# A change to a kernel

A Trainium2 kernel in raw Bass. Each change is traced through the code before it is run; then its result is given, and at the end why.

## The inputs

From the reference program:

~~~python
D_MODEL = 1024
BATCH = 1
SEQ = 1024
DEPTH = 1
GRID_W = 64
CTX_LEN = 256
HEAD_DIM = 64
A_HEADS = 8
A_KV_HEADS = 2
A_WINDOW = 128
A_BLOCK = 128
B_HEADS = 8
NA_MAX_KH = 8
NA_KW = 16
NA_ROW_BLOCK = 2
A_WIDTH = A_HEADS * HEAD_DIM
A_KV_WIDTH = A_KV_HEADS * HEAD_DIM
B_WIDTH = B_HEADS * HEAD_DIM
MIX_WIDTH = A_WIDTH + B_WIDTH
IN_COLS = A_WIDTH + 2 * A_KV_WIDTH + 3 * B_WIDTH
FFN_HIDDEN = -(-8 * D_MODEL // (3 * 256)) * 256
N_MOD = 6
ROPE_BASE = 10000.0
EPS = 1e-6
CHUNK = 64
N_MIXERS = 4
GLA_HEADS = 4
GLA_DK = (D_MODEL // 2) // GLA_HEADS
GLA_DV = D_MODEL // GLA_HEADS
GLA_GATE_RANK = 16
GLA_TAU = 16.0
GLA_IN = 2 * GLA_HEADS * GLA_DK + 2 * GLA_HEADS * GLA_DV + GLA_GATE_RANK
POOL_WINDOWS = (2, 4, 8, 16)
POOL_GROUPS = len(POOL_WINDOWS)
POOL_GW = D_MODEL // POOL_GROUPS
SSD_DINNER = 2 * D_MODEL
SSD_HEADDIM = 64
SSD_HEADS = SSD_DINNER // SSD_HEADDIM
SSD_GROUPS = 4
SSD_HPG = SSD_HEADS // SSD_GROUPS
SSD_STATE = 128
SSD_CONV = 4
SB_HEADS = 16
def setup_inputs(seed=0):
    out = dict(first_inputs(seed))
    for name, value in second_inputs(seed + 1).items():
        if name != "x":
            out[name + "_2"] = value
    return out
def setup_inputs(seed=0):
    import zlib
    import numpy as np
    out = dict(_drawn_inputs(seed))
    spreads = {}
    factors = {'norm1_g': 3.813,
     'qn_a': 8.0,
     'kn_a': 8.0,
     'sink_a': 8.0,
     'qn_b': 8.0,
     'kn_b': 8.0,
     'rpb_b': 8.0,
     'on_a': 3.027,
     'on_b': 3.03,
     'ffn_norm_w_2': 4.519,
     'final_norm_w_2': 2.851,
     'gla_norm_w_2': 5.305,
     'ffn_conv_b_2': 4.504}
    for name, (base, spread) in spreads.items():
        noise = np.random.default_rng([zlib.crc32(name.encode()), seed]).standard_normal(out[name].shape)
        drawn = base * np.exp(spread * noise) if base else spread * noise
        out[name] = __import__('jax').numpy.asarray(drawn.astype(out[name].dtype))
    for name, factor in factors.items():
        out[name] = (out[name] * factor).astype(out[name].dtype)
    return out
~~~

## The kernel

This version passes the check below. Parts that the changes do not touch are left out, as marked.

~~~python
from contextlib import ExitStack
import numpy as np
import concourse.bass as bass
from concourse import mybir
F = mybir.dt.float32
R = mybir.dt.float32r
BF = mybir.dt.bfloat16
ALU = mybir.AluOpType
ACT = mybir.ActivationFunctionType
AX = mybir.AxisListType.X
KB = 1024
BIG = 1.0e30
# ... lines 13 to 23 left out
FIRST_BLOCKS = [(0, 0), (1, 0), (2, 0), (0, 1), (1, 1), (2, 1), (3, 0), (3, 1)]
NF = len(FIRST_BLOCKS)
ORDER = (1, 5, 2, 6, 7, 3, 4)
PART = {1: "b11", 2: "b21", 6: "t2", 7: "t3", 5: "t1", 3: "b22", 4: "t4"}
PROD = [None] * NF + [(q, p) for q in range(2, NPAIR) for p in ORDER]
AT = {_p: _t for _t, _p in enumerate(PROD)}
NP = len(PROD)
# ... lines 31 to 33 left out
NB = NP + len(DOWN)
RING = 6
PHYS = {"f1": (4, 5, 0, 2, 1, 3), "f2": (4, 5, 1, 3, 0, 2)}
# ... lines 37 to 41 left out
def down_at(g, m):
    return NP + 8 * g + m
def last_load_use(r):
    if r < 4:
        return FIRST_BLOCKS.index((r, 1))
    if r < NSLAB:
        return AT[r // 2, 4 if r % 2 else 3]
    return NP + r - NSLAB
# ... lines 50 to 52 left out
    def mark(self, event):
        self.n += 1
        assert self.at.setdefault(event, self.n) == self.n, event
        return self.sem, 1
# ... lines 57 to 65 left out
class Slots:
    def __init__(self, n):
        self.n, self.i, self.of, self.back, self.held = n, 0, {}, [[] for _ in range(n)], None
    def take(self, e, name, *back):
# ... lines 70 to 73 left out
        for signal, event in self.back[j]:
            e.wait_ge(*signal(event))
# ... lines 76 to 133 left out
def build(nc, T, out):
# ... lines 135 to 157 left out
    AH = o
# ... lines 159 to 161 left out
    V = U + 64
# ... lines 163 to 224 left out
    fh = [at(f"fh{j}", V + 60 * KB + 4 * KB * j if j < 6 else AH + 4 * KB * (j - 6), [128, 1024], R) for j in range(8)]
    fl = [at(f"fl{j}", V + 84 * KB + 4 * KB * j if j < 6 else AH + 4 * KB * (j - 4), [128, 1024], R) for j in range(8)]
    ff = [at(f"ff{j}", V + 84 * KB + 4 * KB * j if j < 6 else AH + 4 * KB * (j - 4), [128, 1024], F) for j in range(8)]
# ... lines 228 to 250 left out
    with ExitStack() as ctx:
        S = [ctx.enter_context(nc.psum_tensor(f"S{i}", [128, 1024], F)) for i in range(3)]
# ... lines 253 to 255 left out
        def signal(name):
            signals.append(Signal(sem(name)))
            return signals[-1]
        def landing(name, n, per=1):
            return Landing([sem(f"{name}{i}") for i in range(n)], per)
        l_const, l_crow, l_cs, l_cb, l_sink = (landing("l_" + n, 1, k) for n, k in
                                               (("const", 3), ("crow", 2), ("cs", 1), ("cb", 1), ("sink", 1)))
        l_x, l_raw, l_mod, l_mr, l_bias = (landing("l_" + n, k) for n, k in
                                           (("x", 8), ("raw", 3), ("mod", 4), ("mr", 3), ("bias", 2)))
        s_head = [sem("l_head0"), sem("l_head1")]
        l_xt, l_spill, l_w2, l_out = landing("l_xt", 8), landing("l_spill", 1, 8), landing("l_w2", 1), landing("l_out", 1, 8)
        l_rf, l_hid, l_hl = landing("l_rf", 4), landing("l_hid", 2), landing("l_hl", 8)
        l_keep = landing("l_keep", 8)
        w_hi, w_lo = signal("w_hi"), signal("w_lo")
        made, summed, turned = signal("made"), signal("summed"), signal("turned")
        mod_made, l_turn = signal("mod_made"), landing("l_turn", 1, 8)
        scored, weighed, joined, swung = signal("scored"), signal("weighed"), signal("joined"), signal("swung")
        gated, held_g, kv_made, o_made = signal("gated"), signal("held_g"), signal("kv_made"), signal("o_made")
        a_set, a_sq, a_ln, a_rs, a_aff = (signal("a_" + n) for n in ("set", "sq", "ln", "rs", "aff"))
        a_vv, a_k, a_exp, a_pt, a_out, a_col = (signal("a_" + n) for n in ("vv", "k", "exp", "pt", "out", "col"))
        a_sink, a_osq, a_hh, a_act = (signal("a_" + n) for n in ("sink", "osq", "hh", "act"))
        a_gate, a_gd, a_v, a_q, a_o, a_gsq = (signal("a_" + n) for n in ("gate", "gd", "v", "q", "o", "gsq"))
        a_ub, a_tap, a_y = signal("a_ub"), signal("a_tap"), signal("a_y")
        d_mod, d_mv, d_xr, d_hh, d_hl, d_ev = (signal("d_" + n) for n in ("mod", "mv", "xr", "hh", "hl", "ev"))
        d_nrm, d_rp, d_set, d_ot, d_nm, d_pl = (signal("d_" + n) for n in ("nrm", "rp", "set", "ot", "nm", "pl"))
# ... lines 281 to 287 stand in the diff
        SL, ML, BANK = Slots(3), Slots(2), {}
        def wslot(f, n):
            return PHYS[f][n % RING]
        def block_src(f, n):
            if n >= NP:
                r = NSLAB + n - NP
                return rf[r % 4][:, 0:128 * DNG[DOWN[n - NP][0]]]
            if n < NF:
                s, half = FIRST_BLOCKS[n]
                return rf[s][:, HALF[half]]
            q, p = PROD[n]
            a, b = rf[2 * q % 4], rf[(2 * q + 1) % 4]
            return {1: a[:, 0:512], 2: a[:, 512:1024], 6: a[:, 0:512], 7: b[:, 0:512], 5: s1t[:, q % 2, :],
                    3: a[:, 512:1024], 4: b[:, 512:1024]}[p]
        def block_ready(f, n):
            if n >= NP:
                return l_rf(load_index(f, NSLAB + n - NP))
            if n < NF:
                return l_rf(load_index(f, FIRST_BLOCKS[n][0]))
            q, p = PROD[n]
            return d_s((f, q, p)) if p in (6, 7, 5, 3) else l_rf(load_index(f, 2 * q + (p == 4)))
        def mod_landing(m):
            return (l_mod, m) if m < 4 else (l_rf, m - 4)
        def l_row(n):
            landed, i = mod_landing(n)
            return landed(i)
        def load_index(f, r):
# ... lines 315 to 320 stand in the diff
        def given_up(f, t):
            q, p = PROD[t]
            return {1: [(a_cp, (f, q))], 5: [(d_u, (f, q, 5))], 2: [(d_c, (f, q, 11))], 6: [(d_u, (f, q, 6))],
                    7: [(d_c, (f, q, 22)), (d_u, (f, q, 7))], 3: [(d_c, (f, q, 12))], 4: [(d_c, (f, q, 21))]}[p]
        def part_src(part, j):
            return xt[:, j + 4 * (part[1] == "2"), HALF[part[2] == "2"]]
        def row_free(f, s):
            if f == "f2":
                return a_ub(("f2", s))
            return a_act(("f1", s)) if s < 2 else d_mul(("f1", 1, s - 2))
        def turned_out(k, half):
            return S[SL.of["turn"]][:, HALF[half]] if k == 0 else M[ML.of["turn", k, half]][:, :]
        def unit_rs(u):
            return rsl if u == NU - 1 else rsq if u > VALUES else rs
        def unit_tile(u):
            kind, m, rope = UNITS[u]
            if kind == "q":
                return (qa if rope else qb)[:, m, :], 1024
            return (ka[:, :] if rope else kb[:, m, :]), 1280
        def tensor_program(e):
            def step(w, name, kt, mm, k, j, hi, lo, jc=None, cx=None, each=None, parts=(0, 1, 2)):
                for n in parts:
                    wt, x = ((wh, hi), (wl, hi), (wh, lo))[n]
                    if n == 2 and each is not None:
                        each(k)
# ... lines 346 to 428 left out
            def mod_block(m):
                e.wait_ge(*l_hl(m))
# ... lines 431 to 624 left out
            def part_event(f, part, j, lo):
                if not lo:
                    return a_th((f, part, j))
# ... lines 628 to 668 left out
            def ffn(f, dn):
                first_rows(f)
                for t in range(NF, NP):
                    q, p = PROD[t]
                    o, part = quarter(q, p), PART[p]
                    if t < NF + 6:
                        e.wait_ge(*row_free(f, t % 6 // 2))
                    else:
                        for signal_, event in given_up(f, t - 6):
                            e.wait_ge(*signal_(event))
                    e.wait_ge(*w_hi((f, t)))
                    e.wait_ge(*w_lo((f, t)))
                    hi, lo = wbh[wslot(f, t)], wbl[wslot(f, t)]
                    for k in range(4):
                        if q == 2 and part[0] == "t":
                            e.wait_ge(*part_event(f, part, k, False))
                        e.matmul(o, hi[:, k, :], th[part][:, k, :], start=k == 0, stop=False)
                        e.matmul(o, lo[:, k, :], th[part][:, k, :], start=False, stop=False)
                        if q == 2 and part[0] == "t":
                            e.wait_ge(*part_event(f, part, k, True))
                        i = e.matmul(o, hi[:, k, :], tl[part][:, k, :], start=False, stop=k == 3)
                    i.then_inc(*made.mark((f, t)))
                SL.back = [[x for t in range(NP - 6, NP) if t % 6 // 2 == i for x in given_up(f, t)] for i in range(3)]
                SL.i = 2
                def down(g, m, j, k, halves=(0, 1)):
                    t, a = down_at(g, m), GROUP.index(g) + k
                    hi, lo = wbh[wslot(f, t)], wbl[wslot(f, t)]
                    if k == 0:
# ... lines 697 to 703 stand in the diff
                        first, last = k == 0 and n_ == 0, k == DNG[g] - 1 and n_ == 2
                        for r in halves:
                            i = e.matmul(S[j][:, HALF[r]], wt[:, k, :], x[:, HALF[r]], start=first, stop=last)
                    if k == DNG[g] - 1:
                        i.then_inc(*made.mark((f, t) if 1 in halves else ("half", (f, t))))
                js = [SL.take(e, (f, down_at(0, m)), (d_res, (f, down_at(0, m)))) for m in range(2)]
                for k in range(DNG[0]):
                    for m in range(2):
                        down(0, m, js[m], k)
                for g, m in DOWN[2:]:
                    t = down_at(g, m)
                    final = g == len(DNG) - 1
                    j = SL.take(e, (f, t), (d_res, res_event((f, t), m, final)))
                    for halves in ((0,), (1,)) if final and m == 7 else ((0, 1),):
                        for k in range(DNG[g]):
                            down(g, m, j, k, halves)
            def hi_lo(tag):
                return (lambda k: a_hh((tag, k))), (lambda k: p_hl((tag, k)) if k % 2 else d_hl((tag, k)))
            ffn("f1", "d1")
            sum_squares("nm")
            def turn_kv(w):
                kind, m = PLAN[w]
                n = w - FIRST["gv"]
                j = SL.take(e, ("turn", w), (d_kd, m) if kind == "gk" else (a_v, m))
                e.wait_ge(*d_gt(w))
# ... lines 729 to 828 left out
            ffn("f2", "d2")
            sum_squares("out")
        def scalar_program(e):
            def split_hi(w):
# ... lines 833 to 836 left out
                if w in (FIRST["gl"], FIRST["gl"] + 1):
                    e.wait_ge(*made(("f1", NB - 1)))
# ... lines 839 to 842 left out
                e.activation(flat(wh[:, w % 2, :, :])[:, 0:n], raw[:, w % 3, 0:n], ACT.Copy).then_inc(*w_hi.mark(w))
            e.wait_ge(*l_const(0))
            e.activation(csl[:, :], csl[:, :], ACT.Silu).then_inc(*a_set.mark("csl"))
            e.activation(idb[:, :], ID, ACT.Copy)
            e.activation(mlb[:, :], cst[:, C_ML:C_ML + 128], ACT.Copy)
            e.activation(mrb[:, :], cst[:, C_MR:C_MR + 128], ACT.Copy).then_inc(*a_set.mark("masks"))
# ... lines 849 to 864 left out
            for k in range(8):
# ... lines 866 to 871 left out
                e.activation(hh[:, k, :], xk[:, 0:1024], ACT.Copy).then_inc(*a_hh.mark(("in", k)))
                e.wait_ge(*a_aff(("c", k)))
                e.activation(hch[:, k, :], xk[:, 1024:1280], ACT.Copy).then_inc(*a_hh.mark(("inc", k)))
            def unit_norm(u):
                kind, m, rope = UNITS[u]
                j = SL.of["sum", u]
                if kind == "v":
# ... lines 879 to 882 left out
                    e.activation(vv[:, 0:8, c:c + 128], S[j][:, :].rearrange("p (a b) -> p a b", b=128), ACT.Copy)
                    e.activation(vv[:, 8:10, c:c + 128], M[jc][:, 0:256].rearrange("p (a b) -> p a b", b=128), ACT.Copy).then_inc(*a_vv.mark(u))
# ... lines 885 to 914 left out
            for s in range(2, NU):
                if s == NU - 1:
                    e.wait_ge(*made(NU - 2))
                    e.wait_ge(*p_rope(ROPED))
                    e.activation(qs[0][0:64, :], qa[0:64, 0, :], ACT.Copy).then_inc(*a_k.mark(("q", 0)))
                    e.activation(kh[0][0:64, :], ka[0:64, :], ACT.Copy).then_inc(*a_k.mark(("k", 0)))
# ... lines 921 to 923 left out
                if s == VALUES:
                    e.wait_ge(*a_vv(VALUES - 1))
                    e.wait_ge(*p_rope(ROPED))
                    for n in range(2):
                        e.activation(vh[:, n, :, 0:64], vv[:, :, 64 * n:64 * n + 64], ACT.Copy).then_inc(*a_k.mark(("v", n)))
            e.wait_ge(*l_sink(0))
            e.activation(snk[:, 8:16], snk[:, 0:8], ACT.Copy, scale=-1.0).then_inc(*a_set.mark("sink"))
# ... lines 931 to 948 left out
            for i in range(NI + 5):
# ... lines 950 to 955 left out
                if 2 <= i < NI + 2:
                    k0, L = ITEMS[i - 2][5:]
                    nt = (256 + L + 127) // 128
                    for half in range(1 + LAST_HALF[i - 2]):
# ... lines 960 to 965 left out
                        e.activation(flat(pt[:, i % 2, 0, 4 * half:4 * half + x, :]), src, ACT.Copy).then_inc(*a_pt.mark((i - 2, half)))
                if i < NI:
# ... lines 968 to 972 left out
                    if b >= 6 and n < 7:
                        g = 8 + HEADS[n + 1][1]
                        e.activation(S[i % 2][:, 640:641], snk[:, g:g + 1], ACT.Copy).then_inc(*a_col.mark((n + 1, i % 2)))
                    e.activation(pp[:, i % 3, 0:w], S[i % 2][:, 0:w], ACT.Exp, bias=nmx[:, c:c + 1], scale=-1.0,
                                 accum_out=den[:, c:c + 1]).then_inc(*a_exp.mark(i))
                    if i == 0:
                        e.wait_ge(*summed(NU - 1))
                        e.activation(rsl[:, :], S[SL.of["sum", NU - 1]][:, :], ACT.Copy).then_inc(*a_ln.mark(NU - 1))
                if i >= 5:
# ... lines 982 to 985 left out
                    e.activation((oa if kind == "a" else ob)[:, b, 64 * h:64 * h + 64], S[i % 2][:, 960:1024],
                                 ACT.Copy).then_inc(*a_out.mark(i - 5))
# ... lines 988 to 1006 left out
            def turn_out(k):
                g = vec[:, V_ONA + k:V_ONA + k + 1]
                for half in range(2):
                    e.wait_ge(*turned(("out", k, half)))
                    e.activation(hh[:, k, HALF[half]], turned_out(k, half), ACT.Copy, scale=g).then_inc(*a_hh.mark(("out", k, half)))
# ... lines 1012 to 1033 left out
            def normed(tag):
                rstd(tag, rs2)
                for c, r in enumerate(HALF):
                    e.wait_ge(*d_y((tag, 0, c)))
                    e.activation(hh[:, 0, r], tt_[:, TT[tag, 0], r], ACT.Copy).then_inc(*a_hh.mark((tag, 0) if c else (tag, 0, 0)))
                for k in range(1, 8):
                    e.wait_ge(*d_y((tag, k)))
                    e.activation(hh[:, k, :], tt_[:, TT[tag, k], :], ACT.Copy).then_inc(*a_hh.mark((tag, k)))
# ... lines 1042 to 1052 left out
            def block_hi(f, w0, n):
                if n >= NB:
                    return
                e.wait_ge(*block_ready(f, n))
                if n >= RING:
                    e.wait_ge(*made((f, n - RING)))
                elif n >= 2:
                    e.wait_ge(*made(w0 + (6 if n < 4 else 7)))
                x = block_src(f, n)
                e.activation(flat(wbh[wslot(f, n)][:, :, :])[:, 0:x.shape[1]], x, ACT.Copy).then_inc(*w_hi.mark((f, n)))
            def ending(f, w0, tag, res):
                for m in range(8):
# ... lines 1065 to 1067 left out
                    if m in (3, 6):
                        block_hi(f, w0, (m - 3) // 3)
                    if m == 6:
                        block_hi(f, w0, 2)
                        block_hi(f, w0, 3)
            def part_hi(f, part, j):
# ... lines 1074 to 1078 left out
                e.activation(th[part][:, j, :], src, ACT.Copy).then_inc(*a_th.mark((f, part, j)))
            def keep(f, t):
                q, p = PROD[t]
                e.wait_ge(*made((f, t)))
                if q >= 4:
                    e.wait_ge(*d_u((f, q - 2, 6)))
                    e.wait_ge(*d_c((f, q - 2, 11)))
                e.activation(cp1[:, q % 2, :], quarter(q, p), ACT.Copy).then_inc(*a_cp.mark((f, q)))
            def gate(q, c):
                s, r = c // 10 - 1, HALF[c % 10 - 1]
                e.wait_ge(*d_c(("f1", q, c)))
                e.activation(sg[:, s, r], sg[:, s, r], ACT.Silu).then_inc(*a_act.mark(("f1", q, c)))
# ... lines 1091 to 1097 left out
                    e.wait_ge(*(l_hid(NHID + n - 24) if q % 2 else d_mul(("f2", q - 1, s))))
                e.activation(buf[:, s, :], ub[:, 2 * (q % 2) + s, 2:1026], ACT.Identity, scale=vec[:, V_CW + 88 + n:V_CW + 89 + n],
                             bias=vec[:, V_CB + n:V_CB + n + 1]).then_inc(*a_tap.mark(("f2", q, s)))
            def gate_row(q, s):
                if q % 2 == 0:
                    e.wait_ge(*d_tap(("f2", q, s, 1)))
                    e.activation(tg[:, s, :], tg[:, s, :], ACT.Silu).then_inc(*a_act.mark(("f2", q, s)))
            def after(f, w0, t):
                q, p = PROD[t]
                if p == 1:
                    keep(f, t)
                if t < NP - 2:
                    block_hi(f, w0, t + RING)
                if f == "f1" and q % 2 == 0:
                    if p == 6:
                        gate(q, 11)
                    elif p == 3:
                        gate(q, 22)
                    elif p == 4:
                        gate(q, 12)
                        gate(q, 21)
                if f == "f2":
                    if p == 3:
                        tap(q, 0)
                    elif p == 4:
# ... lines 1123 to 1128 stand in the diff
                    e.wait_ge(*d_y((tag, 0, c)))
                    if shift is not None:
                        e.activation(xt[:, 0, r], xt[:, 0, r], ACT.Identity, bias=shift[:, 0:1]).then_inc(*a_shift.mark(0 if c else (0, 0)))
                        e.wait_ge(*a_shift(0 if c else (0, 0)))
                    part_hi(f, ("b11", "b12")[c], 0)
                block_hi(f, w0, 4)
                block_hi(f, w0, 5)
                for k in range(1, 8):
                    e.wait_ge(*d_y((tag, k)))
                    if shift is not None:
                        e.activation(xt[:, k, :], xt[:, k, :], ACT.Identity, bias=shift[:, k:k + 1]).then_inc(*a_shift.mark(k))
                        e.wait_ge(*a_shift(k))
                    for part in ("b11", "b12") if k < 4 else ("b21", "b22"):
                        part_hi(f, part, k % 4)
                for part in ("t1", "t3", "t4"):
                    for j in range(4):
                        part_hi(f, part, j)
                    if part == "t1":
                        for n in range(6, 9):
                            block_hi(f, w0, n)
                e.wait_ge(*p_tl((f, "b22", 3)))
                e.wait_ge(*d_t((f, "t4", 3)))
                if f == "f2":
                    e.wait_ge(*d_set("ub"))
                for s in range(3):
                    n = FIRST_BLOCKS.index((s, 1))
                    e.wait_ge(*made((f, n)))
                    if f == "f2":
                        e.activation(ub[:, s, 2:1026], S[s][:, :], ACT.Copy).then_inc(*a_ub.mark((f, s)))
                    elif s < 2:
                        e.activation(sg[:, s, :], S[s][:, :], ACT.Silu).then_inc(*a_act.mark((f, s)))
                    block_hi(f, w0, 9 + s)
                    if s == 0:
                        for j in range(4):
                            part_hi(f, "t2", j)
                block_hi(f, w0, 12)
                if f == "f2":
                    tap(0, 0)
                    tap(0, 1)
                    e.wait_ge(*made((f, FIRST_BLOCKS.index((3, 1)))))
                    for h in range(2):
                        e.activation(ub[:, 3, 2 + 512 * h:514 + 512 * h], M[h][:, :], ACT.Copy).then_inc(*a_ub.mark((f, 3, h)))
# ... lines 1171 to 1181 stand in the diff
                    t = down_at(g, m)
                    block_hi(f, w0, t + RING)
                    if g == len(DNG) - 1:
                        square(out_tag, m, (f, t))
                        if out_tag == "out" and m < 7:
                            e.wait_ge(*a_sq((out_tag, m)))
                            e.activation(xt[:, m, :], xt[:, m, :], ACT.Copy, scale=vec[:, V_FIN + m:V_FIN + m + 1]).then_inc(*a_y.mark((out_tag, m)))
            ending("f1", w0, "n2", "out")
            ffn("f1", w0, "n2", mv[:, M_MOD + 24:M_MOD + 32], "nm")
            split_hi(FIRST["gl"])
            split_hi(FIRST["gl"] + 1)
            normed("nm")
            def turn_kv(w):
                kind, m = PLAN[w]
                if kind == "gv":
                    e.wait_ge(*turned(w))
                    if m == 0:
                        e.wait_ge(*l_spill(0))
                    e.activation(vo[:, m // 2, :, 128 * (m % 2):128 * (m % 2) + 128],
                                 S[SL.of["turn", w]][:, :].rearrange("p (a b) -> p a b", b=128), ACT.Copy).then_inc(*a_v.mark(m))
            jd, jg = SL.of["decay"], ML.of["ends"]
            Z, Dm = S[jd][:, 0:512], S[jd][:, 512:1024]
            def decay(i):
                e.wait_ge(*gated(i))
                e.activation(ge[:, :], Z, ACT.Abs).then_inc(*a_gate.mark(("abs", i)))
# ... lines 1207 to 1242 left out
            def read_out():
                h, c = lag.pop(0)
                if c % 8 == 7:
# ... lines 1246 to 1249 left out
                    e.activation(go_[:, h % 2, :, x:x + 512], S[SL.of["o", h, c // 8]][:, :].rearrange("p (a b) -> p a b", b=512),
                                 ACT.Copy).then_inc(*a_o.mark((h, c // 8)))
# ... lines 1252 to 1263 left out
            for m in range(4):
# ... lines 1265 to 1268 left out
                e.activation(gq[:, m, :], S[SL.of[w]][:, :], ACT.Copy, scale=float(128 ** -0.5)).then_inc(*a_q.mark(m))
            def form(k):
# ... lines 1271 to 1273 left out
                e.activation(hh[:, k, :], vo_part(k), ACT.Copy).then_inc(*a_hh.mark(("go", k)))
# ... lines 1275 to 1293 left out
        def vector_program(e):
# ... lines 1295 to 1483 left out
            def weight_sums(f, q, parts):
                a, b = rf[2 * q % 4], rf[(2 * q + 1) % 4]
                a11, a12, a21, a22 = a[:, 0:512], a[:, 512:1024], b[:, 0:512], b[:, 512:1024]
                for p in parts:
                    if p == 5:
                        e.wait_ge(*l_rf(load_index(f, 2 * q)))
                        e.wait_ge(*l_rf(load_index(f, 2 * q + 1)))
                        if q >= 4:
                            e.wait_ge(*w_lo((f, AT[q - 2, 5])))
                        i = e.tensor_tensor(s1t[:, q % 2, :], a21, a22, ALU.add)
                    elif p == 7:
                        e.wait_ge(*d_s((f, q, 5)))
                        i = e.tensor_tensor(a21, a11, a21, ALU.subtract)
                    elif p == 6:
                        e.wait_ge(*d_s((f, q, 7)))
                        e.wait_ge(*w_lo((f, AT[q, 1])))
                        i = e.tensor_tensor(a11, s1t[:, q % 2, :], a11, ALU.subtract)
                    else:
                        e.wait_ge(*d_s((f, q, 6)))
                        e.wait_ge(*w_lo((f, AT[q, 2])))
                        i = e.tensor_tensor(a12, a12, a11, ALU.subtract)
                    i.then_inc(*d_s.mark((f, q, p)))
# ... lines 1506 to 1547 left out
            def part_sums(f, tag, gain, shifted):
# ... lines 1549 to 1558 left out
                def ready(k):
                    e.wait_ge(*(a_shift(k) if shifted else d_y((tag, k) if k else (tag, 0, 1))))
                for k in range(4):
                    scaled(k)
                for j in range(4):
                    ready(j)
                    e.tensor_tensor(tf["t1"][:, j, :], xt[:, j, 512:1024], xt[:, j, 0:512], ALU.subtract).then_inc(*d_t.mark((f, "t1", j)))
                for k in range(4, 8):
                    scaled(k)
                for j in range(4):
                    a0, a1, b0, b1 = (xt[:, k, r] for k in (j, j + 4) for r in HALF)
                    ready(j + 4)
                    e.tensor_tensor(tf["t3"][:, j, :], b1, a1, ALU.subtract).then_inc(*d_t.mark((f, "t3", j)))
                    e.wait_ge(*d_t((f, "t3", j)))
                    e.tensor_tensor(tf["t2"][:, j, :], tf["t3"][:, j, :], a0, ALU.add).then_inc(*d_t.mark((f, "t2", j)))
                    e.wait_ge(*d_t((f, "t2", j)))
                    e.tensor_tensor(tf["t4"][:, j, :], b0, tf["t2"][:, j, :], ALU.subtract).then_inc(*d_t.mark((f, "t4", j)))
            def third_lo(f, part):
                for j in range(4):
                    e.wait_ge(*a_th((f, part, j)))
                    e.tensor_tensor(tl[part][:, j, :], tf[part][:, j, :], th[part][:, j, :].bitcast(F),
                                    ALU.subtract).then_inc(*d_tl.mark((f, part, j)))
            def quarter_sum(f, t):
                q, p = PROD[t]
                if p in (1, 5):
                    return
                s = q % 2
                e.wait_ge(*made((f, t)))
                if p == 2:
# ... lines 1588 to 1593 stand in the diff
                    e.wait_ge(*d_u((f, q, 6)))
                    e.tensor_tensor(cu4[:, s, :], cu2[:, s, :], quarter(q, 5), ALU.add).then_inc(*d_u.mark((f, q, 5)))
                elif p == 7:
                    e.wait_ge(*d_u((f, q, 5)))
                    e.tensor_tensor(quarter_dst(f, q, 22), cu4[:, s, :], quarter(q, 7), ALU.add).then_inc(*d_c.mark((f, q, 22)))
                    e.tensor_tensor(cu2[:, s, :], cu2[:, s, :], quarter(q, 7), ALU.add).then_inc(*d_u.mark((f, q, 7)))
                elif p == 3:
                    e.tensor_tensor(quarter_dst(f, q, 12), cu4[:, s, :], quarter(q, 3), ALU.add).then_inc(*d_c.mark((f, q, 12)))
                else:
                    e.wait_ge(*d_u((f, q, 7)))
                    e.tensor_tensor(quarter_dst(f, q, 21), cu2[:, s, :], quarter(q, 4), ALU.add).then_inc(*d_c.mark((f, q, 21)))
            def quarter_dst(f, q, c):
                s, h = c // 10 - 1, c % 10 - 1
                if f == "f2":
                    return ub[:, 2 * (q % 2) + s, 2 + 512 * h:514 + 512 * h]
                return (pr if q % 2 else sg)[:, s, HALF[h]]
            def after_f1(t):
                q, p = PROD[t]
                c = {1: None, 5: None, 2: 11, 6: None, 7: 22, 3: 12, 4: 21}[p]
                if c is not None:
                    s, r = c // 10 - 1, HALF[c % 10 - 1]
                    if q % 2 and c in (11, 22):
                        e.wait_ge(*l_hid(q - 3 + s))
                    if q == 2:
                        e.wait_ge(*d_mul(("f1", 1, s, 1) if s else ("f1", 1, s)))
                    elif q % 2 == 0:
                        e.wait_ge(*d_mul(("f1", q - 1, c)))
                quarter_sum("f1", t)
                if c is not None and q % 2:
                    e.wait_ge(*d_c(("f1", q, c)))
                    e.wait_ge(*a_act(("f1", q - 1, c)))
                    e.tensor_tensor(pr[:, s, r], pr[:, s, r], sg[:, s, r], ALU.mult).then_inc(*d_mul.mark(("f1", q, c)))
            def taps(q, s):
                n, buf = 2 * (q // 2) + s + (22 if q % 2 else 0), tv if q % 2 else tg
                e.wait_ge(*a_tap(("f2", q, s)))
                for i in range(2):
                    c = V_CW + 44 * (1 - i) + n
                    if i:
                        e.wait_ge(*d_tap(("f2", q, s, 0)))
                    e.scalar_tensor_tensor(buf[:, s, :], ub[:, 2 * (q % 2) + s, 1 - i:1025 - i], vec[:, c:c + 1], buf[:, s, :],
                                           ALU.mult, ALU.add).then_inc(*d_tap.mark(("f2", q, s, i)))
                if q % 2:
                    e.wait_ge(*d_tap(("f2", q, s, 1)))
                    e.wait_ge(*a_act(("f2", q - 1, s)))
                    e.tensor_tensor(tv[:, s, :], tv[:, s, :], tg[:, s, :], ALU.mult).then_inc(*d_mul.mark(("f2", q, s)))
            def after_f2(t):
                q, p = PROD[t]
                if p in (2, 7):
                    e.wait_ge(*d_tap(("f2", q - 2, 0 if p == 2 else 1, 1)))
                quarter_sum("f2", t)
# ... lines 1644 to 1649 stand in the diff
            def ffn(f, dn, tag, gain, gate):
                part_sums(f, tag, gain, f == "f1")
                e.wait_ge(*p_tl((f, "b22", 3)))
                e.wait_ge(*d_t((f, "t4", 3)))
                if f == "f2":
                    for s in range(4):
                        i = e.memset(ub[:, s, 0:2], 0.0)
                    i.then_inc(*d_set.mark("ub"))
                third_lo(f, "t1")
                weight_sums(f, 2, (5, 7))
                if f == "f1":
                    e.wait_ge(*made((f, FIRST_BLOCKS.index((2, 1)))))
                    e.wait_ge(*a_act((f, 0)))
                    e.tensor_tensor(pr[:, 0, :], S[2][:, :], sg[:, 0, :], ALU.mult).then_inc(*d_mul.mark((f, 1, 0)))
                weight_sums(f, 2, (6,))
                third_lo(f, "t2")
                third_lo(f, "t3")
                if f == "f1":
                    e.wait_ge(*made((f, FIRST_BLOCKS.index((3, 1)))))
                    e.wait_ge(*a_act((f, 1)))
                    for h, r in enumerate(HALF):
                        e.tensor_tensor(pr[:, 1, r], M[h][:, :], sg[:, 1, r], ALU.mult).then_inc(*d_mul.mark((f, 1, 1, h)))
# ... lines 1672 to 1688 stand in the diff
                        taps(NPAIR - 1, 0)
                        taps(NPAIR - 1, 1)
                for g, m in DOWN:
                    t = down_at(g, m)
                    last = g == len(DNG) - 1
                    if g == 0:
                        e.wait_ge(*l_xt((8 if f == "f1" else 24) + m))
                    residual(m, (f, t), (f, t), None if gate is None else gate[:, m:m + 1], last and m == 7)
                    if g == 0 and m < 4:
                        hidden(f, dn, 4 + m)
                    if 1 <= g < len(DNG) - 1 and 2 <= m < 2 + DNG[g + 1]:
                        a = GROUP.index(g + 1) + m - 2
                        if a >= 8:
                            hidden(f, dn, a)
            ffn("f1", "d1", "n2", mv[:, M_G2:M_G2 + 8], mv[:, M_MOD + 40:M_MOD + 48])
            normed("nm", vec[:, V_MIX:V_MIX + 8])
            wl_, wv = FIRST["gl"], FIRST["gv"]
            e.memset(glr[:, :], 1.0).then_inc(*d_set.mark("glr"))
            e.wait_ge(*made(wl_))
            e.wait_ge(*d_set("glr"))
            e.tensor_copy(glr[0:16, :], S[SL.of[wl_]][0:16, :]).then_inc(*d_gt.mark(wl_))
            Z = S[SL.of["decay"]][:, 0:512]
            def turn_kv(w):
                kind, m = PLAN[w]
                if kind == "gk":
# ... lines 1714 to 1775 left out
            ffn("f2", "d2", "nf", vec[:, V_FFN:V_FFN + 8], None)
# ... lines 1777 to 1782 left out
        def gpsimd_program(e):
# ... lines 1784 to 1892 left out
                    e.tensor_tensor(hl[:, k, :], tt_[:, TT[tag, k], :], hh[:, k, :].bitcast(F), ALU.subtract).then_inc(*p_hl.mark((tag, k)))
            def block_lo(f, n):
                if n >= NB:
                    return
                x = block_src(f, n)
                c = x.shape[1]
                h, l = (flat(y[wslot(f, n)][:, :, :])[:, 0:c] for y in (wbh, wbl))
                e.wait_ge(*w_hi((f, n)))
                e.tensor_tensor(l, x, h.bitcast(F), ALU.subtract).then_inc(*w_lo.mark((f, n)))
            def ending(f, w0, tag):
                split_lo(w0 + 2)
                split_lo(w0 + 3)
                for m in range(8):
                    if 2 <= m < 6:
                        split_lo(w0 + m + 2)
                    square(tag, m)
                    if m in (3, 6):
                        block_lo(f, (m - 3) // 3)
                    if m == 6:
                        block_lo(f, 2)
                        block_lo(f, 3)
            def part_lo(f, k):
                for part in ("b11", "b12") if k < 4 else ("b21", "b22"):
                    j = k % 4
                    src = part_src(part, j)
# ... lines 1918 to 1924 stand in the diff
                    part_lo(f, k)
                    if k in (1, 2):
                        block_lo(f, 3 + k)
                for n in range(6, 14):
                    block_lo(f, n)
                for t in range(NF, NP):
                    if t < NP - 2:
                        block_lo(f, t + RING)
                    if t in (NP - 3, NP - 1):
                        for a in range(2):
                            hidden(dn, a + t - NP + 3)
                block_lo(f, NP + 4)
                block_lo(f, NP + 5)
                for g, m in DOWN:
                    block_lo(f, down_at(g, m) + RING)
                    if g == 0 and m < 4:
                        hidden(dn, 4 + m)
                    if g == len(DNG) - 1:
                        square(tag, m)
                    if 1 <= g < len(DNG) - 1 and 2 <= m < 2 + DNG[g + 1]:
                        a = GROUP.index(g + 1) + m - 2
                        if a >= 8:
                            hidden(dn, a)
            ending("f1", w0, "n2")
            ffn("f1", "d1", "nm")
# ... lines 1950 to 1985 left out
            ffn("f2", "d2", "out")
        def sync_program(e):
# ... lines 1988 to 1995 left out
            def load_block(m):
                e.dma_start(mpe[:, m, :], T["w_mod0"][m]).then_inc(*l_hl.inc(m))
# ... lines 1998 to 2089 left out
            def keep_x(f, res, k):
                e.wait_ge(*d_res(res_event((res, k), k)))
                e.dma_start(T["keep" + f[1]][k], xt[:, k, :]).then_inc(*l_keep.inc(k + (8 if f == "f2" else 0)))
            def store_hidden(f, q, parts=(0, 1)):
                for s in parts:
                    a = 2 * (q // 2) + s
                    if f == "f1" and q == 1:
                        e.wait_ge(*d_mul((f, 1, 1, 1) if s else (f, 1, 0)))
                    else:
                        e.wait_ge(*d_mul((f, q, 21 if s else 12) if f == "f1" else (f, q, s)))
                    e.dma_start(T["hid" + f[1]][a], (pr if f == "f1" else tv)[:, s, :]).then_inc(*l_hid.inc(a + (NHID if f == "f2" else 0)))
            def load_hidden(f, a):
# ... lines 2102 to 2104 left out
                e.dma_start(ff[a % 8][:, :], T["hid" + f[1]][a]).then_inc(*l_hl.inc(hidden_index(f, a)))
            def load_x(f, k):
                last = NPAIR - 1
                if f == "f1":
# ... lines 2109 to 2115 left out
                elif k < 4:
                    e.wait_ge(*d_tap((f, last - 1 + k // 2, k % 2, 1)))
                elif k < 6:
                    e.wait_ge(*d_mul((f, last, k - 4)))
                    e.wait_ge(*d_tap((f, last, 1, 1)))
# ... lines 2121 to 2124 left out
                e.dma_start(xt[:, k, :], T["keep" + f[1]][k]).then_inc(*l_xt.inc(k + (8 if f == "f1" else 24)))
# ... lines 2126 to 2137 left out
            def ffn(f):
                last = NPAIR - 1
                for q in range(2, NPAIR):
# ... lines 2141 to 2144 left out
                    if f == "f1" and 8 <= q < 12:
# ... lines 2146 to 2148 left out
                for a in range(8):
                    if a in (0, 2, 6):
                        e.wait_ge(*made((f, AT[last, {0: 2, 2: 6, 6: 7}[a]])))
# ... lines 2152 to 2180 left out
            ending("f1", FIRST["out"], "out")
            ffn("f1")
            for n in range(3):
                load_slab(FIRST["gl"] + n, w_lo(("f1", last_load_use(NLOAD - 3 + n))))
            for k in range(8):
                e.wait_ge(*d_res(res_event(("f1", down_at(len(DNG) - 1, k)), k)))
# ... lines 2187 to 2338 left out
~~~

## The check

Each version is built for the chip and then run in the instruction-level simulator with its race detector on. The run must end, and the outputs must be finite and agree with the reference within bounds. A version can fail by a data race, a semaphore race, a deadlock, NaN or inf, wrong values, a read of memory that it has not written, or a refusal by the build. The simulator fills memory that was never written with NaN and refuses most reads of bytes that still belong to an earlier tile.

## Change 1, to the kernel above

~~~diff
--- before.py
+++ after.py
@@ -281,7 +281,7 @@
         d_rdn, d_mr, d_k, d_osc, d_res, d_y = (signal("d_" + n) for n in ("rdn", "mr", "k", "osc", "res", "y"))
         d_mul, d_fh, d_gz, d_gt, d_kd, d_st = (signal("d_" + n) for n in ("mul", "fh", "gz", "gt", "kd", "st"))
         d_gn, d_tap, d_fin = signal("d_gn"), signal("d_tap"), signal("d_fin")
-        a_cp, a_th, a_shift = signal("a_cp"), signal("a_th"), signal("a_shift")
+        a_cp, a_th, a_shift, a_fh = signal("a_cp"), signal("a_th"), signal("a_shift"), signal("a_fh")
         d_c, d_u, d_s, d_t, d_tl, p_tl = (signal(n) for n in ("d_c", "d_u", "d_s", "d_t", "d_tl", "p_tl"))
         p_xr, p_hl, p_rope, p_k, p_v = (signal("p_" + n) for n in ("xr", "hl", "rope", "k", "v"))
         p_out, p_osc, p_x2, p_fl, p_gsq = (signal("p_" + n) for n in ("out", "osc", "x2", "fl", "gsq"))
@@ -315,6 +315,8 @@
             return r + 4 + (NLOAD if f == "f2" else 0)
         def hidden_index(f, a):
             return a + 8 + (0 if f == "f1" else 16 if a % 8 in (6, 7) else 24)
+        def hidden_hi(dn, a):
+            return (a_fh if dn == "d2" and a < 4 else d_fh)((dn, a))
         def quarter(q, p):
             x = AT[q, p] % 6
             return S[x // 2][:, HALF[x % 2]]
@@ -697,7 +699,7 @@
                         e.wait_ge(*w_hi((f, t)))
                         e.wait_ge(*w_lo((f, t)))
                     if m == 0:
-                        e.wait_ge(*d_fh((dn, a)))
+                        e.wait_ge(*hidden_hi(dn, a))
                     for n_, (wt, x) in enumerate(((hi, fh[a % 8]), (lo, fh[a % 8]), (hi, fl[a % 8]))):
                         if n_ == 2 and m == 0:
                             e.wait_ge(*p_fl((dn, a)))
@@ -1123,6 +1125,9 @@
                         tap(q, 1)
                         gate_row(q, 0)
                         gate_row(q, 1)
+            def hidden(dn, a):
+                e.wait_ge(*l_hl(hidden_index("f2", a)))
+                e.activation(fh[a % 8][:, :], ff[a % 8][:, :], ACT.Copy).then_inc(*a_fh.mark((dn, a)))
             def ffn(f, w0, tag, shift, out_tag):
                 rstd(tag, rs2)
                 for c, r in enumerate(HALF):
@@ -1171,11 +1176,19 @@
                     tap(1, 0)
                 block_hi(f, w0, 13)
                 if f == "f2":
+                    keep(f, NF)
+                    block_hi(f, w0, NF + RING)
+                    block_hi(f, w0, NF + 1 + RING)
                     gate_row(0, 0)
                     tap(1, 1)
+                    block_hi(f, w0, NF + 2 + RING)
+                    block_hi(f, w0, NF + 3 + RING)
                     gate_row(0, 1)
-                for t in range(NF, NP):
+                for t in range(NF + (4 if f == "f2" else 0), NP):
                     after(f, w0, t)
+                    if f == "f2" and t in (NP - 3, NP - 1):
+                        for a in range(2):
+                            hidden("d2", a + t - NP + 3)
                 block_hi(f, w0, NP + 4)
                 block_hi(f, w0, NP + 5)
                 for g, m in DOWN:
@@ -1588,6 +1601,7 @@
                     e.wait_ge(*a_cp((f, q)))
                     e.tensor_tensor(quarter_dst(f, q, 11), cp1[:, s, :], quarter(q, 2), ALU.add).then_inc(*d_c.mark((f, q, 11)))
                 elif p == 6:
+                    e.wait_ge(*a_cp((f, q)))
                     if q >= 4:
                         e.wait_ge(*d_c((f, q - 2, 21)))
                     e.tensor_tensor(cu2[:, s, :], cp1[:, s, :], quarter(q, 6), ALU.add).then_inc(*d_u.mark((f, q, 6)))
@@ -1644,6 +1658,23 @@
                 if p == 4 and q < NPAIR - 1:
                     taps(q, 0)
                     taps(q, 1)
+            def first_sums_f2():
+                weight_sums("f2", 3, (5, 7))
+                taps(0, 0)
+                quarter_sum("f2", AT[2, 6])
+                taps(0, 1)
+                e.wait_ge(*d_tap(("f2", 0, 0, 1)))
+                quarter_sum("f2", AT[2, 2])
+                weight_sums("f2", 3, (6,))
+                e.wait_ge(*d_tap(("f2", 0, 1, 1)))
+                quarter_sum("f2", AT[2, 7])
+                quarter_sum("f2", AT[2, 3])
+                taps(1, 0)
+                quarter_sum("f2", AT[2, 4])
+                weight_sums("f2", 3, (3,))
+                taps(1, 1)
+                taps(2, 0)
+                taps(2, 1)
             def hidden(f, dn, a):
                 e.wait_ge(*l_hl(hidden_index(f, a)))
                 e.tensor_copy(fh[a % 8][:, :], ff[a % 8][:, :]).then_inc(*d_fh.mark((dn, a)))
@@ -1672,17 +1703,14 @@
                 third_lo(f, "t4")
                 weight_sums(f, 2, (3,))
                 if f == "f2":
-                    taps(0, 0)
-                    taps(0, 1)
-                for t in range(NF, NP):
+                    first_sums_f2()
+                for t in range(NF + (7 if f == "f2" else 0), NP):
                     (after_f1 if f == "f1" else after_f2)(t)
-                    if f == "f2" and t in (NF + 3, NF + 5):
-                        taps(1, (t - NF - 3) // 2)
                     if t + RING + 1 < NP:
                         q, p = PROD[t + RING + 1]
                         if q >= 3:
                             weight_sums(f, q, {1: (5, 7), 6: (6,), 3: (3,)}.get(p, ()))
-                    if t in (NP - 3, NP - 1):
+                    if f == "f1" and t in (NP - 3, NP - 1):
                         for a in range(2):
                             hidden(f, dn, a + t - NP + 3)
                     if f == "f2" and t == NP - 1:
@@ -1918,7 +1946,7 @@
                     e.wait_ge(*a_th((f, part, j)))
                     e.tensor_tensor(tl[part][:, j, :], src, th[part][:, j, :].bitcast(F), ALU.subtract).then_inc(*p_tl.mark((f, part, j)))
             def hidden(dn, a):
-                e.wait_ge(*d_fh((dn, a)))
+                e.wait_ge(*hidden_hi(dn, a))
                 e.tensor_tensor(fl[a % 8][:, :], ff[a % 8][:, :], fh[a % 8][:, :].bitcast(F), ALU.subtract).then_inc(*p_fl.mark((dn, a)))
             def ffn(f, dn, tag):
                 for k in range(8):
~~~

### Trace

1. The hunks, in order.
   - A new signal `a_fh`.
   - A helper `hidden_hi`, which picks `a_fh` for "d2" with a < 4 and `d_fh` otherwise.
   - TensorE `down` waits on that helper.
   - ScalarE gains `hidden`, which reads `ff` and writes `fh`.
   - The ScalarE f2 flow issues `keep(8)` and `block_hi` 14 to 17 by hand, starts its loop at t=12, and runs `hidden` for a=0..3.
   - `quarter_sum` p==6 gains an `a_cp` wait.
   - VectorE gains `first_sums_f2`, starts its f2 loop at t=15, and keeps the first four hidden copies only for f1.
   - GpSimd `hidden` waits on the helper.

2. Indices. `NF` is 8 and `ORDER` is (1,5,2,6,7,3,4). So t=8..14 are (2,1),(2,5),(2,2),(2,6),(2,7),(2,3),(2,4). Pair 3 is t=15..21, and (4,1) is t=22. NP-3, NP-2 and NP-1 are products 7, 3 and 4 of the last pair.

3. Does ScalarE lose work by starting at t=12? The old trips t=8..11 called `keep` at t=8 and `block_hi(t + 6)` = 14, 15, 16, 17. The p==6 branch of `after` is f1 only, and p==3 and p==4 come at 13 and 14. The new lines issue exactly `keep(f, 8)` and 14, 15, 16, 17. Trip 12 then issues 18. Nothing is lost or doubled.

4. Does VectorE lose work by starting at t=15? The old trips 8..14 gave quarter sums 2, 6, 7, 3, 4, and `taps(1,0)`, `taps(1,1)`, `taps(2,0)`, `taps(2,1)`. The look-ahead `PROD[t + 7]` gave 15=(3,1), hence (5,7); 18=(3,6); and 20=(3,3). Trip 14 looked at 21=(3,4), which gives nothing. Trip 15 looks at 22=(4,1) and makes the (4,(5,7)) sums. `first_sums_f2` contains all of these and the two earlier taps of pair 0.

5. Reordered sums: product 6 (t=11) now comes before product 2 (t=10). It reads `cp1`, which ScalarE writes, and the old order relied on the wait in p==2. The new `e.wait_ge(*a_cp((f, q)))` covers that read. `made(11)` also covers the read of product 5 at t=9, because the Trainium skill's TensorE page says matmuls complete in program order. For f1 the added wait is already met by p==2.

6. Is `ub` overwritten too soon? t=10 and t=13 write row 0, and t=12 and t=14 write row 1. Row 0 is read by ScalarE `tap(0,0)` and VectorE `taps(0,0)`. The line `e.wait_ge(*d_tap(("f2", 0, 0, 1)))` stands before t=10, and step i=1 followed i=0 and `a_tap`. The wait for `("f2", 0, 1, 1)` stands before t=12. Both rows are free when written. Later trips such as t=17 still wait for `d_tap` of q-2=1, which `taps(1,0)` marks.

7. PSUM reuse: t=14 waits `given_up(8)`, which is `a_cp`; t=15 waits `d_u` 5; t=16 waits `d_c` 11; t=17 waits `d_u` 6. Each mark still follows the read of that bank. `HALF` slices are 512 fp32, one bank, so each quarter holds its own bank. `d_u` is still marked 6, 5, 7 and `d_c` 11, 22, 12, 21.

8. Can the new orders form a cycle? ScalarE `keep(8)` and `block_hi` 14, 15 need made(8), made(9) and slabs 5, 6. `gate_row(0,0)` needs `taps(0,0)`, behind VectorE's `weight_sums` 3 (5,7). Those need slabs 6 and 7, whose buffers are released by early blocks 5 and 7. `block_hi(16)` needs `d_s(3,5)`, already first on VectorE. `block_hi(17)` needs made(11), whose weights (block 11) and `row_free` come earlier. VectorE's t=11 sum needs made(11) and `a_cp(2)`, both ahead of `gate_row(0,1)`, which needs the later `taps(0,1)`. No cycle so far.

9. Onward: `weight_sums` (3,(6,)) needs w_lo(15), and GpSimd makes 14, 15 in order after w_hi. `block_hi(18)` then needs `d_s(3,6)`. `taps(1,0)` needs `a_act(0,0)`, already issued. The t=14 sum needs made(14), which needs `a_cp` and block 14. (3,(3,)) needs w_lo(17). `block_hi(20)` needs `d_s(3,3)`. `tap(2,1)` reuses `tg` row 1 and needs `d_mul(1,1)`, issued before `taps(2,0)`, which itself needs only `tap(2,0)` from trip 13. The chain advances.

10. Is `rf` altered under a reader? (3,7) writes the first half of slab 7 after both (5) operands were read, ordered by `d_s` 5. (3,6) waits w_lo(15), and (3,3) waits w_lo(17). GpSimd's low split follows the ScalarE high split, so both readers are past.

11. The moved `hidden`: does ScalarE write `fh[0]`, `fh[1]` while something still uses that space? The old VectorE copy ran after made(NP-3). On ScalarE, `after(NP-3)` ends with `block_hi(NP+3)`, which waits made(NP-3), the same event. `hidden` then waits `l_hl`, and sync loads a=0 after made(last,2) and a=2 after made(last,6). For a=2, 3 the copies follow `tap(last,1)`. The address map of every neighbour is left out, but the printed waits cover the matmul readers.

12. Does the ScalarE wait on `l_hl` hang? Loads 0 and 1 were met before VectorE ran products 3 and 4 of the last pair, so they do not hang on those sums. Could they hang on ScalarE's `tap(last,0)`, now behind `hidden`? That tap feeds `d_tap` and `d_mul` of the last pair, which VectorE formerly produced after `hidden`; a dependence would have hung before. GpSimd's place is consistent: `block_lo(NP+3)`, hidden 0, 1, hidden 2, 3, `block_lo(NP+4)`, and ScalarE issues in that same order.

13. Consumers of the copies: TensorE and GpSimd both use `hidden_hi`. `fl` is written over `ff` in place, and GpSimd does that after `a_fh`, so ScalarE's read is finished. f2 with a >= 4 and all of d1 stay on `d_fh` with VectorE. Reuse at a=8 passes through a load whose wait lines are left out; printed matmul users follow `a_fh`. An activation Copy from F to R in SBUF is the form already used for `hh` and `th`.

14. Semaphore count: the printed signals and landings come to roughly 145 before the one new signal, against the 256 on the core that the Trainium skill's overview states, of which some are reserved. One more likely fits.

15. Weighing: no work is dropped, and each reordered sum keeps an order with its source. The riskiest new access is ScalarE's write of `fh[0]` ahead of the last sums; `block_hi(NP+3)` with made(NP-3) and the `l_hl` wait close it. The early product-6 read of `cp1` is closed by the added `a_cp` wait. The forecast is a pass, with residual doubt on the omitted sync and layout lines.

Verdict before the run: it passes the check (chance of passing: 84 in 100).

### Result

The version passed the check. It also gave the right result on a Trainium2 chip.

## Why change 1 passed

A near version failed with a data race:

~~~text
RaceCondition: Single-core race (core 0)
READ(cp1_109) without proper synchronization with prior op WRITE(cp1_109) which is Activation instruction #1217, but this READ is only synchronized with Activation instructions through #1211.
Prior Instruction I-18874 : ACT Activation wait:S[made]>=267 out=[dt.float32@cp1_109_set:[[1024, 128], [1, 512]]] in=[dt.float32@S1_set:[[1024, 128], [1, 512]], 0, 1, 0] func=ActivationFunctionType.Copy  update:S[a_cp]++1
[cut]
~~~

From that version to this one:

~~~diff
--- before.py
+++ after.py
@@ -1602,4 +1602,5 @@
                     e.tensor_tensor(quarter_dst(f, q, 11), cp1[:, s, :], quarter(q, 2), ALU.add).then_inc(*d_c.mark((f, q, 11)))
                 elif p == 6:
+                    e.wait_ge(*a_cp((f, q)))
                     if q >= 4:
                         e.wait_ge(*d_c((f, q - 2, 21)))
@@ -1663,6 +1664,8 @@
                 quarter_sum("f2", AT[2, 6])
                 taps(0, 1)
+                e.wait_ge(*d_tap(("f2", 0, 0, 1)))
                 quarter_sum("f2", AT[2, 2])
                 weight_sums("f2", 3, (6,))
+                e.wait_ge(*d_tap(("f2", 0, 1, 1)))
                 quarter_sum("f2", AT[2, 7])
                 quarter_sum("f2", AT[2, 3])
~~~

The easiest break is `first_sums_f2`, which runs `quarter_sum("f2", AT[2, 6])` before `quarter_sum("f2", AT[2, 2])`. Product 6 reads `cp1[:, s, :]`, written by ScalarE's `keep`. In the old order product 2 came first, and its `e.wait_ge(*a_cp((f, q)))` covered both reads. With the order turned, `made((f, t))` orders the read after the matmul only, not after the ScalarE copy. The added `e.wait_ge(*a_cp((f, q)))` in the p == 6 branch supplies the missing order.

The near version's message, whose printed part does not show the reading instruction, fits this pair: an unsynchronized READ of `cp1_109` against the Activation Copy from `S1_set` that updates `a_cp`. That version lacked the wait.

It also lacked `e.wait_ge(*d_tap(("f2", 0, 0, 1)))` and `e.wait_ge(*d_tap(("f2", 0, 1, 1)))`, which order the `taps` reads of `ub` before the sums overwrite those rows. The printed message does not mention `ub`; without those two waits alone the result is not run.

The rule comes from the code and the message: a read of another engine's output needs a wait that covers the producer's write, as the wait on `a_cp` does here. The Trainium skill's overview agrees that engines synchronize only through semaphores.

The trace in hindsight. The forecast was right. Step 5 decided it: it found the moved product-6 read of `cp1` and closed it with the added `a_cp` wait; step 6 closed the `ub` rows. Step 12's argument about `tap(last,0)` holds: the tap reads the `ub` half that VectorE's product 3 sum fills at NP-2, and its `d_tap` and `d_mul` come later still, all of them behind VectorE's `hidden` for a=0, 1 in the old order, so a load that needed the tap would have hung there too. The pass settles that no such hang occurs. Steps 11, 12 and 13 rested on left-out load waits and addresses; step 14's total was an estimate. The pass settles those doubts for the simulator, and the chip gave the right result.

To carry over. When a change reorders consumers on one engine, check each moved read for a cross-engine wait that only the formerly earlier consumer made, and each moved overwrite for the readers it must follow.
